# Re-homing of the first expert pair's gate/up weight units, and a later transpose of the routing weights through another PSUM bank

A Trainium2 kernel in raw Bass, reviewed for correctness before it was run.

## The reference

~~~python
import math
import jax, jax.numpy as jnp
from jax import lax
import numpy as np
D_MODEL = 1024
BATCH = 1
SEQ = 256
DEPTH = 1
N_META = 16
BLOCK = 128
PREFIX = BLOCK
N_PAD = PREFIX - N_META
ATT_HEADS = 16
ATT_KV_HEADS = 2
ATT_GROUP = ATT_HEADS // ATT_KV_HEADS
ATT_HEAD_DIM = 64
WINDOW = 128
RET_HEADS = 4
RET_KEY_DIM = 128
RET_VALUE_DIM = 256
ATT_Q_W = ATT_HEADS * ATT_HEAD_DIM
ATT_KV_W = ATT_KV_HEADS * ATT_HEAD_DIM
RET_QK_W = RET_HEADS * RET_KEY_DIM
RET_V_W = RET_HEADS * RET_VALUE_DIM
GATE_W = 2 * D_MODEL
SPLIT_POINTS = (ATT_Q_W,
                ATT_Q_W + ATT_KV_W,
                ATT_Q_W + 2 * ATT_KV_W,
                ATT_Q_W + 2 * ATT_KV_W + RET_QK_W,
                ATT_Q_W + 2 * ATT_KV_W + 2 * RET_QK_W,
                ATT_Q_W + 2 * ATT_KV_W + 2 * RET_QK_W + RET_V_W,
                ATT_Q_W + 2 * ATT_KV_W + 2 * RET_QK_W + 2 * RET_V_W)
IN_WIDTH = ATT_Q_W + 2 * ATT_KV_W + 2 * RET_QK_W + 2 * RET_V_W + GATE_W
N_EXPERTS = 32
TOP_K = 4
D_FF = 1024
SWIGLU_ALPHA = 1.702
SWIGLU_LIMIT = 7.0
MOE_BLOCK = 256
EPS = 1e-5
kernel_name = "hybrid_swa_retention_moe_meta"
def rms_norm(x, gain=None):
    xf = x.astype(jnp.float32)
    y = xf * lax.rsqrt(jnp.mean(xf * xf, axis=-1, keepdims=True) + EPS)
    if gain is not None:
        y = y * gain.astype(jnp.float32)
    return y.astype(x.dtype)
def alibi_slopes(n_heads):
    return 2.0 ** (-8.0 * jnp.arange(1, n_heads + 1, dtype=jnp.float32) / n_heads)
def sliding_window_attention(q, k, v, sinks):
    b, l = q.shape[:2]
    nb = l // BLOCK
    qb = q.reshape(b, nb, BLOCK, ATT_KV_HEADS, ATT_GROUP, ATT_HEAD_DIM)
    kb = k.reshape(b, nb, BLOCK, ATT_KV_HEADS, ATT_HEAD_DIM)
    vb = v.reshape(b, nb, BLOCK, ATT_KV_HEADS, ATT_HEAD_DIM)
    pad_prev = ((0, 0), (1, 0), (0, 0), (0, 0), (0, 0))
    k_band = jnp.concatenate([jnp.pad(kb[:, :-1], pad_prev), kb], axis=2)
    v_band = jnp.concatenate([jnp.pad(vb[:, :-1], pad_prev), vb], axis=2)
    k_meta = k[:, N_PAD:PREFIX]
    v_meta = v[:, N_PAD:PREFIX]
    meta_pos = jnp.arange(N_PAD, PREFIX)
    q_pos = jnp.arange(l).reshape(nb, BLOCK)
    slopes = alibi_slopes(ATT_HEADS).reshape(ATT_KV_HEADS, ATT_GROUP)
    sink = sinks.astype(jnp.float32).reshape(ATT_KV_HEADS, ATT_GROUP)
    scale = ATT_HEAD_DIM ** -0.5
    def one_block(args):
        q_blk, kb_blk, vb_blk, qp = args
        kp = jnp.concatenate([qp - BLOCK, qp])
        d_band = qp[:, None] - kp[None, :]
        ok_band = (d_band >= 0) & (d_band < WINDOW) & (kp[None, :] >= PREFIX)
        d_meta = qp[:, None] - meta_pos[None, :]
        ok_meta = d_meta >= 0
        dist = jnp.abs(jnp.concatenate([d_meta, d_band], axis=1)).astype(jnp.float32)
        ok = jnp.concatenate([ok_meta, ok_band], axis=1)
        keys = jnp.concatenate([k_meta, kb_blk], axis=1)
        vals = jnp.concatenate([v_meta, vb_blk], axis=1)
        s = jnp.einsum('bqhgd,bkhd->bhgqk', q_blk, keys).astype(jnp.float32) * scale
        s = s - slopes[:, :, None, None] * dist
        s = jnp.where(ok, s, -jnp.inf)
        sink_col = jnp.broadcast_to(sink[None, :, :, None, None], s.shape[:-1] + (1,))
        p = jax.nn.softmax(jnp.concatenate([s, sink_col], axis=-1), axis=-1)[..., :-1]
        return jnp.einsum('bhgqk,bkhd->bqhgd', p.astype(vals.dtype), vals)
    out = lax.map(one_block, (jnp.moveaxis(qb, 1, 0), jnp.moveaxis(k_band, 1, 0),
                              jnp.moveaxis(v_band, 1, 0), q_pos))
    return jnp.moveaxis(out, 0, 1).reshape(b, l, ATT_Q_W)
def chunkwise_retention(q, k, v):
    out_dtype = q.dtype
    q, k, v = (a.astype(jnp.float32) for a in (q, k, v))
    b, l = q.shape[:2]
    nc = l // BLOCK
    log_g = jnp.log1p(-(2.0 ** (-5.0 - jnp.arange(RET_HEADS, dtype=jnp.float32))))
    idx = jnp.arange(BLOCK, dtype=jnp.float32)
    diff = idx[:, None] - idx[None, :]
    decay_intra = jnp.where(diff >= 0, jnp.exp(log_g[:, None, None] * jnp.maximum(diff, 0.0)), 0.0)
    decay_in = jnp.exp(log_g[None, :] * (idx[:, None] + 1.0))
    decay_out = jnp.exp(log_g[None, :] * (BLOCK - 1.0 - idx[:, None]))
    decay_chunk = jnp.exp(log_g * BLOCK)
    qc = q.reshape(b, nc, BLOCK, RET_HEADS, RET_KEY_DIM)
    kc = k.reshape(b, nc, BLOCK, RET_HEADS, RET_KEY_DIM)
    vc = v.reshape(b, nc, BLOCK, RET_HEADS, RET_VALUE_DIM)
    s = jnp.einsum('bnqhd,bnkhd->bnhqk', qc, kc) * decay_intra
    intra = jnp.einsum('bnhqk,bnkhe->bnqhe', s, vc)
    kv = jnp.einsum('bnkhd,bnkhe->bnhde', kc * decay_out[None, None, :, :, None], vc)
    def step(state, kv_n):
        return state * decay_chunk[:, None, None] + kv_n, state
    init = jnp.zeros((b, RET_HEADS, RET_KEY_DIM, RET_VALUE_DIM), jnp.float32)
    _, prev = lax.scan(step, init, jnp.moveaxis(kv, 1, 0))
    prev = jnp.moveaxis(prev, 0, 1)
    cross = jnp.einsum('bnqhd,bnhde->bnqhe', qc, prev) * decay_in[None, None, :, :, None]
    return (intra + cross).reshape(b, l, RET_HEADS, RET_VALUE_DIM).astype(out_dtype)
def moe_ffn(u, w_router, b_router, w_gate_up, b_gate_up, w_down, b_down):
    shape = u.shape
    t = u.reshape(-1, D_MODEL)
    n = t.shape[0]
    logits = (t @ w_router + b_router).astype(jnp.float32)
    top_logit, top_idx = lax.top_k(logits, TOP_K)
    top_w = jax.nn.softmax(top_logit, axis=-1)
    e_flat = top_idx.reshape(-1)
    tok_flat = jnp.repeat(jnp.arange(n, dtype=jnp.int32), TOP_K)
    w_flat = top_w.reshape(-1)
    order = jnp.argsort(e_flat)
    e_sorted = e_flat[order]
    counts = jnp.bincount(e_flat, length=N_EXPERTS)
    padded = (counts + MOE_BLOCK - 1) // MOE_BLOCK * MOE_BLOCK
    start = jnp.cumsum(counts) - counts
    pend = jnp.cumsum(padded)
    pstart = pend - padded
    dest = pstart[e_sorted] + jnp.arange(n * TOP_K) - start[e_sorted]
    n_rows = (-(-(n * TOP_K) // MOE_BLOCK) + N_EXPERTS) * MOE_BLOCK
    n_blocks = n_rows // MOE_BLOCK
    row_tok = jnp.full((n_rows,), n, jnp.int32).at[dest].set(tok_flat[order])
    row_w = jnp.zeros((n_rows,), jnp.float32).at[dest].set(w_flat[order])
    block_expert = jnp.minimum(
        jnp.searchsorted(pend, jnp.arange(n_blocks) * MOE_BLOCK, side='right'), N_EXPERTS - 1)
    t_pad = jnp.concatenate([t, jnp.zeros((1, D_MODEL), t.dtype)], axis=0)
    def expert_block(args):
        rows, e = args
        xb = t_pad[rows]
        gu = xb @ w_gate_up[e] + b_gate_up[e]
        gate, up = jnp.split(gu, 2, axis=-1)
        gate = jnp.minimum(gate, SWIGLU_LIMIT)
        up = jnp.clip(up, -SWIGLU_LIMIT, SWIGLU_LIMIT)
        act = (up + 1.0) * gate * jax.nn.sigmoid(SWIGLU_ALPHA * gate)
        return act @ w_down[e] + b_down[e]
    out = lax.map(expert_block, (row_tok.reshape(n_blocks, MOE_BLOCK), block_expert))
    out = out.reshape(n_rows, D_MODEL) * row_w[:, None].astype(out.dtype)
    y = jnp.zeros((n + 1, D_MODEL), out.dtype).at[row_tok].add(out)[:n]
    return y.reshape(shape)
def setup_inputs(seed: int = 0) -> dict:
    key = jax.random.key(seed)
    ks = jax.random.split(key, 20)
    f32 = jnp.float32
    nrm = lambda k, s, sc: jax.random.normal(k, s, f32) * sc
    return {
        "x": nrm(ks[0], (BATCH, SEQ, D_MODEL), 1.0),
        "meta_tokens": nrm(ks[1], (N_META, D_MODEL), 1.0),
        "mix_norm_gain": 1.0 + nrm(ks[2], (DEPTH, D_MODEL), 0.02),
        "w_in": nrm(ks[3], (DEPTH, D_MODEL, IN_WIDTH), D_MODEL ** -0.5),
        "q_norm_gain": 1.0 + nrm(ks[4], (DEPTH, ATT_HEAD_DIM), 0.02),
        "k_norm_gain": 1.0 + nrm(ks[5], (DEPTH, ATT_HEAD_DIM), 0.02),
        "attn_sinks": nrm(ks[6], (DEPTH, ATT_HEADS), 0.5),
        "w_attn_branch": nrm(ks[7], (DEPTH, ATT_Q_W, D_MODEL), ATT_Q_W ** -0.5),
        "w_ret_branch": nrm(ks[8], (DEPTH, RET_V_W, D_MODEL), RET_V_W ** -0.5),
        "w_out": nrm(ks[9], (DEPTH, D_MODEL, D_MODEL), D_MODEL ** -0.5),
        "ffn_norm_gain": 1.0 + nrm(ks[10], (DEPTH, D_MODEL), 0.02),
        "w_router": nrm(ks[11], (DEPTH, D_MODEL, N_EXPERTS), D_MODEL ** -0.5),
        "b_router": nrm(ks[12], (DEPTH, N_EXPERTS), 0.01),
        "w_gate_up": nrm(ks[13], (DEPTH, N_EXPERTS, D_MODEL, 2 * D_FF), D_MODEL ** -0.5),
        "b_gate_up": nrm(ks[14], (DEPTH, N_EXPERTS, 2 * D_FF), 0.01),
        "w_down": nrm(ks[15], (DEPTH, N_EXPERTS, D_FF, D_MODEL), D_FF ** -0.5),
        "b_down": nrm(ks[16], (DEPTH, N_EXPERTS, D_MODEL), 0.01),
    }
def reference(x, meta_tokens, mix_norm_gain, w_in, q_norm_gain, k_norm_gain, attn_sinks,
              w_attn_branch, w_ret_branch, w_out, ffn_norm_gain, w_router, b_router,
              w_gate_up, b_gate_up, w_down, b_down):
    b = x.shape[0]
    h = jnp.concatenate([
        jnp.zeros((b, N_PAD, D_MODEL), x.dtype),
        jnp.broadcast_to(meta_tokens.astype(x.dtype)[None], (b, N_META, D_MODEL)),
        x], axis=1)
    l = h.shape[1]
    occupied = (jnp.arange(l) >= N_PAD)[None, :, None, None]
    for layer in range(DEPTH):
        u = rms_norm(h, mix_norm_gain[layer])
        proj = u @ w_in[layer]
        aq, ak, av, rq, rk, rv, rg, gates = jnp.split(proj, SPLIT_POINTS, axis=-1)
        aq = rms_norm(aq.reshape(b, l, ATT_HEADS, ATT_HEAD_DIM), q_norm_gain[layer])
        ak = rms_norm(ak.reshape(b, l, ATT_KV_HEADS, ATT_HEAD_DIM), k_norm_gain[layer])
        av = av.reshape(b, l, ATT_KV_HEADS, ATT_HEAD_DIM)
        y_att = sliding_window_attention(aq, ak, av, attn_sinks[layer])
        rq = rq.reshape(b, l, RET_HEADS, RET_KEY_DIM)
        rk = jnp.where(occupied, rk.reshape(b, l, RET_HEADS, RET_KEY_DIM), 0.0).astype(rq.dtype) * (RET_KEY_DIM ** -0.5)
        rv = rv.reshape(b, l, RET_HEADS, RET_VALUE_DIM)
        y_ret = rms_norm(chunkwise_retention(rq, rk, rv)).reshape(b, l, RET_V_W) * jax.nn.silu(rg)
        g_att, g_ret = jnp.split(jax.nn.sigmoid(gates), 2, axis=-1)
        merged = g_att * (y_att @ w_attn_branch[layer]) + g_ret * (y_ret @ w_ret_branch[layer])
        h = h + merged @ w_out[layer]
        if layer == DEPTH - 1:
            h = h[:, PREFIX:]
        h = h + moe_ffn(rms_norm(h, ffn_norm_gain[layer]), w_router[layer], b_router[layer],
                        w_gate_up[layer], b_gate_up[layer], w_down[layer], b_down[layer])
    return h
_drawn_inputs = setup_inputs
def setup_inputs(seed=0):
    import zlib
    import numpy as np
    out = dict(_drawn_inputs(seed))
    spreads = {}
    factors = {'q_norm_gain': 6.981,
     'k_norm_gain': 4.021,
     'b_router': 3.115,
     'b_gate_up': 8.0,
     'b_down': 8.0}
    for name, (base, spread) in spreads.items():
        noise = np.random.default_rng([zlib.crc32(name.encode()), seed]).standard_normal(out[name].shape)
        drawn = base * np.exp(spread * noise) if base else spread * noise
        out[name] = __import__('jax').numpy.asarray(drawn.astype(out[name].dtype))
    for name, factor in factors.items():
        out[name] = (out[name] * factor).astype(out[name].dtype)
    return out
~~~

## The kernel before

This version passed the check below.

Parts that the change does not touch are left out, as marked.

~~~python
from contextlib import ExitStack
import numpy as np
import concourse.bass as bass
from concourse import mybir
F32 = mybir.dt.float32
I32 = mybir.dt.int32
U32 = mybir.dt.uint32
ALU = mybir.AluOpType
ACT = mybir.ActivationFunctionType
AX = mybir.AxisListType
P = 128
D = 1024
KC = D // P
META, TOK = 16, 256
ALL = META + TOK
BLK = 128
HEADS, DH = 16, 64
PAIRS = HEADS // 2
RH, RDK, RDV = 4, 128, 256
EXPERTS, TOPK, FF = 32, 4, 1024
EPS = 1e-5
ALPHA, LIMIT = 1.702, 7.0
SLOTS = 12
DOUBLES, SPARES = SLOTS // 2, 3
UCOL = 256
CAP = 64
QUARTER = 32
B1K, B2K = META + BLK, META + 2 * BLK
SCW = B1K + B2K
MASKED = -1.0e30
UNITS = (["kv"] + ["q"] * 4 + ["rq"] * 2 + ["rk"] * 2 + ["rg"] * 4 + ["ga"] * 2 + ["rv"] * 4
         + ["wa"] * 2 + ["ga", "wa"] * 2 + ["gr", "wr"] * 4 + ["out"] * 4)
NU = len(UNITS)
# ... lines 34 to 42 left out
CHUNKS = chunk_table()
AT = {c: i for i, c in enumerate(CHUNKS)}
CONST_COLS = {}
def _const_layout():
    at = 0
    for name, n in (("ones", P), ("ident", P), ("heads2", P), ("halves", 2), ("eps", 1), ("eps64", 1), ("slopes", 2 * HEADS), ("fold", EXPERTS),
                    ("tri", P), ("from_1", TOK), ("alibi", SCW), ("decay", RH * TOK), ("decay_meta", RH * TOK)):
        CONST_COLS[name] = (at, n)
        at += n
    return at
N_CONST = _const_layout()
N_CONST_EARLY = CONST_COLS["tri"][0]
PARAM_COLS = {}
def _param_layout():
    at = 0
    for name, n in (("mix_gain", KC), ("ffn_gain", KC), ("q_gain", 1), ("k_gain", 1), ("sinks", HEADS),
                    ("b_router", EXPERTS), ("w_router", KC * EXPERTS), ("b_gate_up", EXPERTS * 16)):
        PARAM_COLS[name] = (at, n)
        at += n
    return at
N_PARAM = _param_layout()
def constants():
# ... lines 65 to 69 left out
    put("ones", np.ones((P, P)))
    put("ident", np.eye(P))
    put("heads2", (p[:, None] // DH == p[None, :] // DH) * 1.0)
    put("halves", (p[:, None] // DH == np.arange(2)[None]) * 1.0)
# ... lines 74 to 77 left out
    put("slopes", np.broadcast_to(by_pair[None, None], (P, 2, PAIRS, 2)))
    put("fold", (p[:, None] % EXPERTS == np.arange(EXPERTS)[None]) * 1.0)
    put("tri", (p[:, None] < p[None, :]) * 1.0)
    put("from_1", np.broadcast_to(np.arange(1, TOK + 1)[None], (P, TOK)))
# ... lines 82 to 93 left out
def build(nc, xT, mix_w, consts, params, b_down, w_gate_up, w_down, out):
    with ExitStack() as ctx:
        def sem(name):
            return ctx.enter_context(nc.semaphore(name))
        ring = ctx.enter_context(nc.sbuf_tensor("ring", [P, SLOTS, 2048], F32))
        arena_bytes = 113280
        arena = ctx.enter_context(nc.sbuf_tensor("arena", [P, arena_bytes // 4], F32))
# ... lines 101 to 132 left out
        rt = 1024
        logits, chosen, wgt, posm = (cut(r_rq, rt + 64 * i, (2, EXPERTS)) for i in range(4))
        top8 = cut(r_rq, rt + 256, (2, 8))
        top8i = cut(r_rq, rt + 272, (2, 8)).bitcast(U32)
# ... lines 137 to 168 left out
        q_norm, q_rho, q_slope = (cut(small, 32 * i, (2, PAIRS, 2)) for i in range(3))
        v_tok = region(2)
        hit = root[:, 0:2 * TOPK * EXPERTS].rearrange("p (t r e) -> p t r e", t=2, r=TOPK)
        soft = region(40)
        s_max, s_neg, s_sink, s_esink, s_sum, s_den, s_rec = (cut(soft, 4 * i, (2, 2)) for i in range(7))
        def const(name, parts=P):
            at, n = CONST_COLS[name]
            return con[0:parts, at:at + n]
        decay_at = at_con + CONST_COLS["decay"][0]
        spare = (arena[:, end_p - 2048:end_p + 2048], arena[:, end_rg - 4096:end_rg], arena[:, decay_at:decay_at + 4096])
        assert len(spare) == SPARES and end_rg - 4096 >= at_att and decay_at + 2048 == at_con + N_CONST
        def param(name):
            at, n = PARAM_COLS[name]
            return par[:, at:at + n]
        ones, ident = const("ones"), const("ident")
        decay = const("decay").rearrange("p (h q) -> p h q", h=RH)
        decay_meta = const("decay_meta", META).rearrange("p (h q) -> p h q", h=RH)
        sinks = param("sinks").rearrange("p (j x) -> p j x", x=2)
        w_rt = param("w_router").rearrange("p (k e) -> p k e", k=KC)
        b_gu = param("b_gate_up").rearrange("p (e c) -> p e c", e=EXPERTS)
        b_gu_quarter = param("b_gate_up").rearrange("p (e c a) -> p a (e c)", e=EXPERTS, a=4)
        slopes = const("slopes").rearrange("p (b j x) -> p b j x", b=2, x=2)
        ps = ctx.enter_context(nc.psum_tensor("ps", [P, 8, 512], F32))
        PROJ, SCORE, PT_META, PT, PV = 0, 2, 4, 5, 7
        COUNT, WT, LOGIT, BIAS = 2, 3, 3, 1
        GATE, UP, DOWN, ADD, Y = 0, 2, 4, 6, 4
        folded, folded_sq = ps[:, COUNT, TOK:TOK + 2 * EXPERTS], ps[:, PROJ, 0:2]
        add_ps = ps[:, ADD:ADD + 2, :].rearrange("p b (c t) -> p b c t", t=TOK)
        landed = [sem(f"landed{i}") for i in range(SLOTS)]
        split_landed = sem("split_landed")
        spare_landed = [sem(f"spare_landed{i}") for i in range(SPARES)]
        pair_landed = [sem(f"pair_landed{i}") for i in range(DOUBLES)]
        tail_landed = [sem(f"tail_landed{i}") for i in range(2)]
        x_in = [sem("x_in0"), sem("x_in1")]
        early_in, params_in, late_in, bdown_in = sem("early_in"), sem("params_in"), sem("late_in"), sem("bdown_in")
        gained = sem("gained")
        zeros_set, bias_zeros = sem("zeros_set"), sem("bias_zeros")
        ones_set, gain_in = sem("ones_set"), sem("gain_in")
        squared = sem("squared")
        mix_stat = sem("mix_stat")
        mix_root = sem("mix_root")
        mix_r = sem("mix_r")
        proj_done, proj_read = sem("proj_done"), sem("proj_read")
        k_sq, k_stat, k_root = sem("k_sq"), sem("k_stat"), sem("k_root")
        k_ready, v_turned, v_ready = sem("k_ready"), sem("v_turned"), sem("v_ready")
        q_sq, q_stat, q_root, q_ready = sem("q_sq"), sem("q_stat"), sem("q_root"), sem("q_ready")
        scored, score_read, biased = sem("scored"), sem("score_read"), sem("biased")
        exped, prob_ready = sem("exped"), sem("prob_ready")
        turned, turn_read, att_done, att_read = sem("turned"), sem("turn_read"), sem("att_done"), sem("att_read")
# ... lines 218 to 227 left out
        h_folded, logit_folded = sem("h_folded"), sem("logit_folded")
        logit_done, top_ready, route_exp = sem("logit_done"), sem("top_ready"), sem("route_exp")
        chosen_ready, counted, pairs_ready = sem("chosen_ready"), sem("counted"), sem("pairs_ready")
        wgt_ready, wgt_turned, wgtT_ready = sem("wgt_ready"), sem("wgt_turned"), sem("wgtT_ready")
        sel_ready, selw_placed, selw_ready = sem("sel_ready"), sem("selw_placed"), sem("selw_ready")
        gu_used, dn_used, first_half = sem("gu_used"), sem("dn_used"), sem("first_half")
        bias_turned, bias_ready, added = sem("bias_turned"), sem("bias_ready"), sem("added")
        gathered, xe_ready = sem("gathered"), sem("xe_ready")
        half_gathered, half_ready = sem("half_gathered"), sem("half_ready")
        raw_copied, gu_turned, gate_read = sem("raw_copied"), sem("gu_turned"), sem("gate_read")
        up_biased, gate_ready = sem("up_biased"), sem("gate_ready")
        sig_ready, act_ready, eout_ready = sem("sig_ready"), sem("act_ready"), sem("eout_ready")
        selw_turned, selwT_ready = sem("selw_turned"), sem("selwT_ready")
        summed, stored = sem("summed"), sem("stored")
        vec_step = sem("vec_step")
        def double(d):
            return ring[:, 2 * d:2 * d + 2].rearrange("p a b -> p (a b)")
        homes = ((double(1), pair_landed[1]), (double(2), pair_landed[2]), (double(3), pair_landed[3]),
                 (spare[0], spare_landed[0]), (double(4), pair_landed[4]), (double(5), pair_landed[5]),
                 (double(0), pair_landed[0]), (spare[2], spare_landed[2]))
        def split_place(x, lo, hi):
            at = 2048 * x + lo
            return r_rv[:, at:at + hi - lo] if at < 3072 else r_gate[:, at - 3072:at - 3072 + hi - lo]
        def first_place(j):
            if j == 4:
                return spare[1], spare_landed[1], 16
            dst, arrived = homes[{0: 0, 1: 1, 2: 2, 3: 3, 5: 4, 7: 5}[j]]
            return dst, arrived, 16
        def place(m, q, odd=None):
            if isinstance(m, int):
                turn_no = 12 * m + q + 6
                dst, arrived = homes[turn_no % 8]
                return dst, arrived, 16 * (turn_no // 8 + 1)
            turn_no = 12 * odd + q + 6
            dst, arrived = homes[turn_no % 8]
            return dst, arrived, 24 * (m - odd) + 16 * (turn_no // 8 + 1)
        one_in = cut(r_p, 0, (TOK,))
        block = ctx.enter_context(nc.Block())
        @block.gpsimd
        def _(pool):
            nc.gpsimd.memset(one_in, 1.0).then_inc(ones_set, 1)
            nc.gpsimd.memset(v_meta, 0.0).then_inc(zeros_set, 1)
            nc.gpsimd.memset(b_dn, 0.0).then_inc(bias_zeros, 1)
            nc.gpsimd.memset(rv_meta, 0.0).then_inc(zeros_set, 1)
            pool.wait_ge(att_done, PAIRS)
            nc.gpsimd.memset(rs_meta, 0.0).then_inc(zeros_set, 1)
            for h in range(RH):
                pool.wait_ge(ret_sq, h + 1)
                half = sq[:, h % 2, 0:TOK]
                nc.gpsimd.tensor_tensor(half, half, sq[:, h % 2, TOK:2 * TOK], ALU.add).then_inc(ret_halved, 1)
            pool.wait_ge(rscored, RH)
# ... lines 279 to 281 left out
        def _(sp):
            for h in range(2):
                sp.dma_start(x_sb[:, 4 * h:4 * h + 4], xT[:, 4 * h:4 * h + 4]).then_inc(x_in[h], 16)
            for u in range(NU):
                if u >= SLOTS:
                    sp.wait_ge(proj_done, 2 * (u - SLOTS + 1))
                sp.dma_start(ring[:, u % SLOTS], mix_w[u]).then_inc(landed[u % SLOTS], 16)
            def gate_up_source(lap, q):
                i, x = divmod(q, 2)
                return w_gate_up[bass.ds(2 * lap + x, 1), :, :].rearrange("o (i p j) n -> (o p) i (j n)", i=4, j=2)[:, i]
            def down_source(lap, q):
                g, x = divmod(q, 2)
                return w_down[bass.ds(2 * lap + x, 1), :, :].rearrange("o (g p j) n -> (o p) g (j n)", g=2, j=4)[:, g]
            def both_experts_source(lap, j):
                i, jj = divmod(j, 2)
                return w_gate_up[2 * lap:2 * lap + 2].rearrange("o (i p j) n -> p i j o n", i=4, j=2)[:, i, jj]
            def down_both_source(lap, g, i):
                return w_down[2 * lap:2 * lap + 2].rearrange("o (g p i j) n -> p g i o (j n)", g=2, i=2, j=2)[:, g, i]
            def slot_free(m, q):
                if q >= 8:
                    sp.wait_ge(gu_used, 8 * m + q + 1)
                elif q < 4:
                    sp.wait_ge(gu_used, 8 * m + q + 5)
                else:
                    sp.wait_ge(dn_used, 4 * m + q - 7)
            def first_units():
                for j in (0, 1, 2, 3, 4, 5, 7):
                    if j < 3:
                        sp.wait_ge(proj_done, 2 * (27 + 2 * j + 1))
                    elif j < 5:
                        sp.wait_ge(proj_read, AT[("wr", KC - 1)] + 1)
                    else:
                        sp.wait_ge(proj_done, 2 * (33 + (j - 5) + 1))
                    dst, arrived, _ = first_place(j)
                    sp.dma_start(dst.rearrange("p (o n) -> p o n", o=2), both_experts_source(0, j)).then_inc(arrived, 16)
            def second_units():
                for q in range(12):
                    if q == 0:
                        sp.wait_ge(proj_done, 2 * NU)
                    elif q == 1:
                        sp.wait_ge(logit_folded, 1)
                        src = both_experts_source(0, 6)
                        for x, (lo, hi) in ((0, (0, 2048)), (1, (0, 1024)), (1, (1024, 2048))):
                            sp.dma_start(split_place(x, lo, hi), src[:, x, lo:hi]).then_inc(split_landed, 16)
                        sp.wait_ge(u2_turned, 2)
                    elif q < 6:
                        sp.wait_ge(gu_used, q - 1)
                    elif q < 8:
                        sp.wait_ge(gu_used, 2 * q - 6)
                    else:
                        slot_free(0, q)
                    dst, arrived, _ = place(0, q)
                    if q < 4:
                        sp.dma_start(dst.rearrange("p (o n) -> p o n", o=2), both_experts_source(1, q)).then_inc(arrived, 16)
                    else:
                        src = gate_up_source(1, q) if q < 8 else down_source(0, q - 8)
                        sp.dma_start(dst, src).then_inc(arrived, 16)
            def pair_units(m, odd, lap, lap_before):
                for q in range(12):
                    dst, arrived, _ = place(m, q, odd)
                    slot_free(m, q)
                    src = gate_up_source(lap, q) if q < 8 else down_source(lap_before, q - 8)
                    sp.dma_start(dst, src).then_inc(arrived, 16)
            def last_gate_up_units(m):
                for q in range(8):
                    dst, arrived, _ = place(m, q, 0)
                    slot_free(m, q)
                    sp.dma_start(dst, gate_up_source(15, q)).then_inc(arrived, 16)
            def last_down_units(m, odd, lap, first_q, pieces):
                for n in range(4):
                    dst, arrived, _ = place(m, first_q + n, odd)
                    slot_free(m, first_q + n)
                    src = down_both_source(lap, n // 2, n % 2)
                    dst = dst.rearrange("p (o n) -> p o n", o=2)
                    if n == 3 and pieces == 2:
                        for jj in range(2):
                            part = slice(jj * D, (jj + 1) * D)
                            sp.dma_start(dst[:, :, part], src[:, :, part]).then_inc(tail_landed[jj], 16)
                    else:
                        sp.dma_start(dst, src).then_inc(arrived, 16)
            first_units()
            second_units()
# ... lines 364 to 381 left out
        def _(pe):
            mm, turn = nc.tensor.matmul, nc.tensor.transpose
            def project(c):
                kind, i = CHUNKS[c]
# ... lines 386 to 397 left out
                for k in range(KC):
                    if kind == "wa":
                        rhs = attT[:, k]
                    elif kind == "wr":
                        rhs = rgT[:, k]
                    elif kind == "out":
                        rhs = merged[:, k]
                    elif kind in ("k", "v", "rk", "rv"):
                        rhs = u_sb[:, k]
                    else:
                        rhs = u_sb[:, k, META:ALL]
                    last = mm(ps[:, PROJ + half, 0:rhs.shape[-1]], w[:, k, half * P:(half + 1) * P], rhs,
                              start=(k == 0), stop=(k == KC - 1))
                last.then_inc(proj_done, 1)
            def mix_stats():
                for k in range(KC):
# ... lines 414 to 445 left out
            def turn_probs(j):
# ... lines 447 to 450 left out
                for b, at in ((0, 0), (1, B1K)):
                    o = ps[:, PT_META, b * BLK:(b + 1) * BLK]
                    turn(o, both[:, SCW + at - QUARTER:SCW + at - QUARTER + P], ident)
                    turn(o[0:QUARTER], both[:, at:at + QUARTER], ident)
                for x in range(2):
                    p_x = prob[:, j % 2, x]
                    for c, at in enumerate((META, B1K + META, B1K + META + BLK)):
                        last = turn(ps[:, PT + x, c * BLK:(c + 1) * BLK], p_x[:, at:at + BLK], ident)
                last.then_inc(turned, 1)
            def attend(j):
# ... lines 461 to 475 left out
            def turn_value(i):
# ... lines 477 to 480 left out
                t = tmp[:, i % 2]
                turn(ps[0:META, bank, 0:P], t[:, 0:META], ident)
                turn(ps[:, bank, P:2 * P], t[:, META:META + BLK], ident)
                turn(ps[:, bank, 2 * P:3 * P], t[:, META + BLK:ALL], ident).then_inc(rv_turned, 1)
            def ret_scores(h):
                if h == 0:
# ... lines 487 to 537 left out
            pe.wait_ge(proj_read, AT[("v", 0)] + 1)
            turn(ps[0:META, PT_META, 0:P], tmp[:, 1, 0:META], ident)
            mm(ps[QUARTER:QUARTER + META, PT_META, 0:P], tmp[:, 1, 0:META], ident, start=True, stop=True)
            turn(ps[:, PT, 0:P], tmp[:, 1, META:META + BLK], ident)
            turn(ps[:, PT, P:2 * P], tmp[:, 1, META + BLK:ALL], ident).then_inc(v_turned, 1)
            for j in range(PAIRS):
                project(AT[("q", j)] + 1)
# ... lines 545 to 584 left out
            def route(g):
                pe.wait_ge(u2_ready, 4 * g + 4)
                for i in range(4):
                    mm(ps[EXPERTS * i:EXPERTS * (i + 1), LOGIT, 0:TOK], w_rt[:, 4 * g + i], u2T[:, 4 * g + i],
                       start=(g == 0), stop=(g == 1), skip_group_check=True)
                pe.wait_ge(h_sq, 4 * g + 4)
                for i in range(4):
                    last = mm(ps[EXPERTS * i:EXPERTS * (i + 1), COUNT, 0:TOK], ones[:, 0:EXPERTS], hsq[:, 4 * g + i],
                              start=(g == 0), stop=(g == 1), skip_group_check=True)
                return last
# ... lines 595 to 599 left out
            def turn_tokens(t):
                for k in range(KC):
                    last = turn(ps[:, Y + 2 * t + k // 4, (k % 4) * P:(k % 4 + 1) * P], u2T[:, k, t * P:(t + 1) * P], ident)
                last.then_inc(u2_turned, 1)
            fold = const("fold")
# ... lines 605 to 611 left out
            for t in range(2):
                last = mm(folded[:, t * EXPERTS:(t + 1) * EXPERTS], part_logit[:, t * P:(t + 1) * P], fold,
                          start=True, stop=True)
            last.then_inc(logit_folded, 1)
            turn_tokens(1)
            for j in range(4):
                for a in range(4):
                    last = mm(ps[EXPERTS * a:EXPERTS * (a + 1), BIAS, j * P:(j + 1) * P],
                              ident.rearrange("p (i j) -> p j i", j=4)[:, j], b_gu_quarter[:, a], start=True, stop=True)
            last.then_inc(bias_turned, 1)
            pe.wait_ge(chosen_ready, 1)
            mm(ps[:, COUNT, 0:EXPERTS], const("tri"), chosen[:, 0], start=True, stop=True)
            mm(ps[:, COUNT, EXPERTS:2 * EXPERTS], ones, chosen[:, 0], start=True, stop=False)
            mm(ps[:, COUNT, EXPERTS:2 * EXPERTS], const("tri"), chosen[:, 1], start=False, stop=True)
            mm(ps[:, COUNT, 2 * EXPERTS:3 * EXPERTS], ones, chosen[:, 0], start=True, stop=False)
            mm(ps[:, COUNT, 2 * EXPERTS:3 * EXPERTS], ones, chosen[:, 1], start=False, stop=True).then_inc(counted, 1)
            def gather_rows(bank, k):
                for t in range(2):
# ... lines 630 to 637 left out
            def landed_unit(where):
                dst, arrived, value = where
                pe.wait_ge(arrived, value)
                return dst
            def gate_up_both(j, home, columns, bank=GATE):
                if home is None:
# ... lines 644 to 646 left out
                for b in range(4):
                    for x, half in enumerate(halves):
                        at = x * 2048 + b * 512
                        last = mm(ps[half, bank + b], columns[:, j, half], split_place(x, b * 512, b * 512 + 512) if home is None else w[:, at:at + 512], start=(j == 0), stop=(j == 7))
                last.then_inc(gu_used, 1)
            def gate_up(i, where, columns, bank=GATE):
                w = [landed_unit(where(2 * i + x)) for x in range(2)]
                for jj in range(2):
                    j = 2 * i + jj
                    for b in range(4):
                        at = jj * 2048 + b * 512
                        for x, half in enumerate(halves):
                            last = mm(ps[half, bank + b], columns[:, j, half], w[x][:, at:at + 512],
                                      start=(j == 0), stop=(j == 7))
                            if jj == 1 and b == 3:
                                last.then_inc(gu_used, 1)
            def turn_hidden(n):
                pe.wait_ge(raw_copied, 2 * n + 2)
                for c in range(16):
                    last = turn(ps[:, GATE + c // 4, (c % 4) * P:(c % 4 + 1) * P], gu_raw[:, c], ident)
                last.then_inc(gu_turned, 1)
            def turn_weighted(m):
# ... lines 669 to 671 left out
                for t in range(2):
                    last = turn(ps[:, ADD, t * P:(t + 1) * P], selw[:, t], ident)
                last.then_inc(selw_turned, 1)
            def down_step(w, g, j, b, x):
# ... lines 676 to 701 left out
                            last = mm(ps[halves[x], DOWN + b], e_act[:, k, halves[x]], w[:, at:at + 512],
                                      start=(k == 0), stop=(k == 7))
                    if b == 0 and k == 7:
                        last.then_inc(first_half, 1)
                if 1 in rows:
                    last.then_inc(dn_used, 1)
            def add_back(m, with_bias=False):
                if with_bias:
                    pe.wait_ge(bdown_in, 16)
                for b in range(4):
                    if not (isinstance(m, int) and 4 * m + b < 2):
                        pe.wait_ge(added, 4 * m + b - 1)
                    for c in range(2):
                        at = (2 * b + c) * P
                        if with_bias:
                            mm(add_ps[:, b % 2, c], b_dn[:, at:at + P], wgtT, start=True, stop=False)
                        last = mm(add_ps[:, b % 2, c], e_out[:, at:at + P], selwT, start=not with_bias, stop=True)
                    last.then_inc(summed, 1)
            def first_pair():
                pe.wait_ge(half_ready, 1)
                for j in range(7):
                    if j == 4:
                        pe.wait_ge(xe_ready, 1)
                    gate_up_both(j, first_place(j) if j != 6 else None, xeT)
                pe.wait_ge(sel_ready, 2)
                for c in range(4):
                    last = gather_rows(DOWN, c)
                last.then_inc(half_gathered, 1)
                gate_up_both(7, first_place(7), xeT)
            def second_gate_up():
                pe.wait_ge(half_ready, 2)
                for j in range(2):
                    gate_up_both(j, place(0, j), xeT_1, DOWN)
                pe.wait_ge(raw_copied, 2)
                for c in range(4, KC):
                    last = gather_rows(GATE - 1, c)
                last.then_inc(gathered, 1)
                for j in (2, 3):
                    gate_up_both(j, place(0, j), xeT_1, DOWN)
                pe.wait_ge(xe_ready, 2)
                turn_hidden(0)
                for i in (2, 3):
                    gate_up(i, lambda q: place(0, q), xeT_1, DOWN)
            def pair(m, odd=None, last_pair=False):
                if not (isinstance(m, int) and m == 0):
                    pe.wait_ge(xe_ready, m + 2)
                    pe.wait_ge(up_biased, m + 1)
                    for i in range(4):
                        gate_up(i, lambda q: place(m, q, odd), xeT)
                pe.wait_ge(act_ready, m + 1)
                if isinstance(m, int) and m == 0:
                    pe.wait_ge(raw_copied, 4)
                else:
                    pe.wait_ge(eout_ready, 2 * m)
                if last_pair:
                    down_both(landed_unit(place(m, 8, odd)), 0, 0)
# ... lines 758 to 760 left out
                    turn_weighted(m)
                    down_both(landed_unit(place(m, 11, odd)), 1, 1)
                    pe.wait_ge(selwT_ready, m + 1)
                    add_back_by_halves(m)
                    return
                else:
                    down(0, [landed_unit(place(m, 8 + x, odd)) for x in range(2)])
                    turn_hidden(m + 1)
                    down(1, [landed_unit(place(m, 10 + x, odd)) for x in range(2)])
                turn_weighted(m)
                if not last_pair:
                    pe.wait_ge(sel_ready, m + 3)
                    pe.wait_ge(gate_read, m + 2)
                    gather(GATE)
                pe.wait_ge(selwT_ready, m + 1)
                pe.wait_ge(eout_ready, 2 * m + 2)
                add_back(m, isinstance(m, int) and m == 1)
            pe.wait_ge(u2tok_ready, 2)
            pe.wait_ge(sel_ready, 1)
            for k in range(KC):
                last = gather_rows(DOWN, k)
                if k == 3:
                    last.then_inc(half_gathered, 1)
            last.then_inc(gathered, 1)
            pe.wait_ge(wgt_ready, 1)
            for t in range(2):
                last = turn(ps[0:EXPERTS, WT, t * P:(t + 1) * P], wgt[:, t], ident)
            last.then_inc(wgt_turned, 1)
            pe.wait_ge(bias_ready, 1)
            pe.wait_ge(wgtT_ready, 1)
            first_pair()
            second_gate_up()
            pe.wait_ge(pairs_ready, 1)
            over = pe.value_load(over_i[0:1, :], min_val=0, max_val=48)
            last_m = pe.compute_val(over + 14)
            pair(0)
            pair(1)
            with pe.Fori(2, last_m, 2) as m:
                pair(m, 0)
                pair(m + 1, 1)
            pair(last_m, 0, True)
            pe.wait_ge(act_ready, last_m + 2)
            pe.wait_ge(eout_ready, 2 * last_m + 2)
            for n in range(3):
                down_both(landed_unit(place(last_m + 1, n, 1)), n // 2, n % 2)
                if n == 1:
                    turn_weighted(last_m + 1)
            w = place(last_m + 1, 3, 1)[0]
            for jj in range(2):
                pe.wait_ge(tail_landed[jj], 16)
                down_both(w, 1, 1, (jj,))
            pe.wait_ge(selwT_ready, last_m + 2)
            add_back_by_halves(last_m + 1)
        @block.scalar
        def _(act):
            A = nc.scalar.activation
# ... lines 817 to 829 left out
            def query(j):
                c = AT[("q", j)]
                act.wait_ge(proj_done, c + 1)
                if j >= 2:
                    act.wait_ge(q_stat, j - 1)
# ... lines 835 to 840 left out
            act.wait_ge(bias_zeros, 1)
            act.dma_start(b_dn[0:EXPERTS], b_down).then_inc(bdown_in, 16)
            query(0)
            act.wait_ge(mix_stat, 2)
# ... lines 845 to 921 left out
            act.wait_ge(logit_done, 1)
            A(part_sq, ps[:, COUNT, 0:TOK], ACT.Copy).then_inc(parts_read, 1)
            act.wait_ge(h_folded, 1)
            A(root_tok, folded_sq, ACT.Sqrt, bias=const("eps"),
              scale=1.0 / D).then_inc(h_root, 1)
            act.wait_ge(top_ready, 1)
            for t in range(2):
                A(wgt[:, t], logits[:, t], ACT.Exp, bias=neg_top[:, t:t + 1]).then_inc(route_exp, 1)
            act.wait_ge(h_r, 1)
            for t in range(2):
# ... lines 932 to 935 left out
            act.wait_ge(bias_turned, 1)
            A(b_gu.rearrange("p e (c j) -> p e c j", j=4), ps[:, BIAS].rearrange("p (j e c) -> p e c j", j=4, c=4),
              ACT.Copy).then_inc(bias_ready, 1)
            act.wait_ge(wgt_turned, 1)
            act.wait_ge(bias_zeros, 2)
            A(wgtT[0:EXPERTS], ps[0:EXPERTS, WT, 0:TOK], ACT.Copy).then_inc(wgtT_ready, 1)
            def raw_gate(n, bank=GATE):
                act.wait_ge(gu_used, 8 * n + 8)
                A(gu_raw[:, 0:8].rearrange("p (g j) f -> p g j f", g=2),
                  ps[:, bank:bank + 2].rearrange("p g (f j) -> p g j f", j=4), ACT.Copy).then_inc(raw_copied, 1)
# ... lines 946 to 978 left out
        def _(dve):
            V = nc.vector
# ... lines 981 to 993 left out
            dve.wait_ge(mix_r, 1)
            def evict(c, dst):
                n = dst.shape[-1]
                dve.wait_ge(proj_done, c + 1)
                V.tensor_tensor(dst, ps[:, PROJ + c % 2, 0:n], r_mix[:, ALL - n:ALL], ALU.mult).then_inc(proj_read, 1)
            evict(0, tmp[:, 0, 0:ALL])
            evict(1, tmp[:, 1, 0:ALL])
# ... lines 1001 to 1082 left out
            def merge(c):
                kind, i = CHUNKS[c]
                b = ps[:, PROJ + c % 2, 0:TOK]
                if kind in ("ga", "gr"):
                    if i >= 4 or kind == "gr":
                        evict(c, gate_sb[:, i % 4])
                elif kind == "wa":
                    dve.wait_ge(gate_sig, i + 1)
                    dve.wait_ge(proj_done, c + 1)
                    V.tensor_tensor(merged[:, i], b, gate_sb[:, i % 4], ALU.mult).then_inc(proj_read, 1)
                elif kind == "wr":
                    dve.wait_ge(gate_sig, KC + i + 1)
                    dve.wait_ge(proj_done, c + 1)
                    gated = tmp[:, (i + 1) % 2, 0:TOK]
                    link(V.tensor_tensor(gated, b, gate_sb[:, i % 4], ALU.mult))
                    V.tensor_tensor(merged[:, i], merged[:, i], gated, ALU.add).then_inc(proj_read, 1)
                elif kind == "out":
                    dve.wait_ge(proj_done, c + 1)
                    h = x_sb[:, i, META:ALL]
                    V.tensor_tensor(h, h, b, ALU.add).then_inc(proj_read, 1)
# ... lines 1103 to 1114 left out
            dve.wait_ge(logit_done, 1)
            V.tensor_copy(part_logit, ps[:, LOGIT, 0:TOK]).then_inc(logit_read, 1)
            dve.wait_ge(h_root, 1)
            V.reciprocal(r_tok, root_tok).then_inc(h_r, 1)
            dve.wait_ge(h_r, 1)
            dve.wait_ge(logit_folded, 1)
            for t in range(2):
                last = V.scalar_tensor_tensor(logits[:, t], folded[:, t * EXPERTS:(t + 1) * EXPERTS], r_tok[:, t:t + 1],
                                              param("b_router"), ALU.mult, ALU.add)
            link(last)
# ... lines 1125 to 1131 left out
            link(V.tensor_scalar(top8f, top8i, 1.0, None, ALU.add))
            i32 = const("from_1")[:, 0:EXPERTS].rearrange("p (a b e) -> p a b e", a=1, b=1)
            link(V.tensor_tensor(hit, i32.to_broadcast([P, 2, TOPK, EXPERTS]),
                                 top8f[:, :, 0:TOPK].rearrange("p t (r o) -> p t r o", o=1).to_broadcast(
                                     [P, 2, TOPK, EXPERTS]), ALU.is_equal))
            link(V.tensor_tensor(hit[:, :, 0:2], hit[:, :, 0:2], hit[:, :, 2:4], ALU.add))
            V.tensor_tensor(chosen, hit[:, :, 0], hit[:, :, 1], ALU.add).then_inc(chosen_ready, 1)
# ... lines 1139 to 1166 left out
            def hidden(n, lap, raw=GATE):
# ... lines 1168 to 1170 left out
                def biased(out, bank, half, sem_read, sem_value):
# ... lines 1172 to 1178 left out
                    dve.wait_ge(sem_read, sem_value)
                dve.wait_ge(gu_used, 8 * n + 8)
                V.tensor_copy(gu_raw[:, 8:16].rearrange("p (g j) f -> p g j f", g=2),
                              ps[:, raw + 2:raw + 4].rearrange("p g (f j) -> p g j f", j=4)).then_inc(raw_copied, 1)
# ... lines 1183 to 1210 left out
            V.tensor_scalar(wgt[:, 0], wgt[:, 0], wrec[:, 0:1], None, ALU.mult)
            V.tensor_scalar(wgt[:, 1], wgt[:, 1], wrec[:, 1:2], None, ALU.mult).then_inc(wgt_ready, 1)
            link(V.tensor_reduce(n_max, ps[:, COUNT, 2 * EXPERTS:3 * EXPERTS], AX.X, ALU.max))
            link(V.tensor_scalar(n_over, n_max, float(CAP), 16.0, ALU.is_gt, ALU.mult))
# ... lines 1215 to 1225 left out
            last_m = dve.compute_val(over + 14)
            dve.wait_ge(wgt_ready, 1)
            dve.wait_ge(bias_ready, 1)
            select(1, 0)
# ... lines 1230 to 1256 left out
def kernel(**inputs):
# ... lines 1258 to 1274 left out
    params = np.concatenate([
        by_feature(a["mix_norm_gain"][0]), by_feature(a["ffn_norm_gain"][0]),
        np.tile(a["q_norm_gain"][0], 2)[:, None], np.tile(a["k_norm_gain"][0], 2)[:, None],
# ... lines 1278 to 1287 left out
    args = [nc.dram_tensor(f"in_{k}", v.shape, F32, kind="ExternalInput").ap() for k, v in arrays.items()]
    out = nc.dram_tensor("out", (P, KC, TOK), F32, kind="ExternalOutput").ap()
# ... lines 1290 to 1294 left out
~~~

## The change

The change puts the first pair's gate/up units 0 to 5 into the rotating `homes` in order and leaves the one-off `spare[1]` to unit 7, which is used last. The second lap can then refill each home after exactly one more `gu_used`, so two special cases disappear. The transpose of the routing weights leaves the critical path before `first_pair`: it runs after seven gate/up units. Its result goes to bank 6, so it no longer occupies a bank that the first pair's gate/up accumulation needs.

~~~diff
--- before.py
+++ after.py
@@ -189,9 +189,9 @@
         b_gu_quarter = param("b_gate_up").rearrange("p (e c a) -> p a (e c)", e=EXPERTS, a=4)
         slopes = const("slopes").rearrange("p (b j x) -> p b j x", b=2, x=2)
         ps = ctx.enter_context(nc.psum_tensor("ps", [P, 8, 512], F32))
         PROJ, SCORE, PT_META, PT, PV = 0, 2, 4, 5, 7
-        COUNT, WT, LOGIT, BIAS = 2, 3, 3, 1
+        COUNT, WT, LOGIT, BIAS = 2, 6, 3, 1
         GATE, UP, DOWN, ADD, Y = 0, 2, 4, 6, 4
         folded, folded_sq = ps[:, COUNT, TOK:TOK + 2 * EXPERTS], ps[:, PROJ, 0:2]
         add_ps = ps[:, ADD:ADD + 2, :].rearrange("p b (c t) -> p b c t", t=TOK)
         landed = [sem(f"landed{i}") for i in range(SLOTS)]
@@ -248,11 +248,11 @@
         def split_place(x, lo, hi):
             at = 2048 * x + lo
             return r_rv[:, at:at + hi - lo] if at < 3072 else r_gate[:, at - 3072:at - 3072 + hi - lo]
         def first_place(j):
-            if j == 4:
+            if j == 7:
                 return spare[1], spare_landed[1], 16
-            dst, arrived = homes[{0: 0, 1: 1, 2: 2, 3: 3, 5: 4, 7: 5}[j]]
+            dst, arrived = homes[j]
             return dst, arrived, 16
         def place(m, q, odd=None):
             if isinstance(m, int):
                 turn_no = 12 * m + q + 6
@@ -304,15 +304,15 @@
                     sp.wait_ge(gu_used, 8 * m + q + 5)
                 else:
                     sp.wait_ge(dn_used, 4 * m + q - 7)
             def first_units():
-                for j in (0, 1, 2, 3, 4, 5, 7):
+                for j in (0, 1, 2, 3, 7, 4, 5):
                     if j < 3:
                         sp.wait_ge(proj_done, 2 * (27 + 2 * j + 1))
-                    elif j < 5:
+                    elif j in (3, 7):
                         sp.wait_ge(proj_read, AT[("wr", KC - 1)] + 1)
                     else:
-                        sp.wait_ge(proj_done, 2 * (33 + (j - 5) + 1))
+                        sp.wait_ge(proj_done, 2 * (33 + (j - 4) + 1))
                     dst, arrived, _ = first_place(j)
                     sp.dma_start(dst.rearrange("p (o n) -> p o n", o=2), both_experts_source(0, j)).then_inc(arrived, 16)
             def second_units():
                 for q in range(12):
@@ -323,12 +323,10 @@
                         src = both_experts_source(0, 6)
                         for x, (lo, hi) in ((0, (0, 2048)), (1, (0, 1024)), (1, (1024, 2048))):
                             sp.dma_start(split_place(x, lo, hi), src[:, x, lo:hi]).then_inc(split_landed, 16)
                         sp.wait_ge(u2_turned, 2)
-                    elif q < 6:
+                    elif q < 8:
                         sp.wait_ge(gu_used, q - 1)
-                    elif q < 8:
-                        sp.wait_ge(gu_used, 2 * q - 6)
                     else:
                         slot_free(0, q)
                     dst, arrived, _ = place(0, q)
                     if q < 4:
@@ -722,15 +720,20 @@
                 for j in range(7):
                     if j == 4:
                         pe.wait_ge(xe_ready, 1)
                     gate_up_both(j, first_place(j) if j != 6 else None, xeT)
+                pe.wait_ge(wgt_ready, 1)
+                for t in range(2):
+                    last = turn(ps[0:EXPERTS, WT, t * P:(t + 1) * P], wgt[:, t], ident)
+                last.then_inc(wgt_turned, 1)
                 pe.wait_ge(sel_ready, 2)
                 for c in range(4):
                     last = gather_rows(DOWN, c)
                 last.then_inc(half_gathered, 1)
                 gate_up_both(7, first_place(7), xeT)
             def second_gate_up():
                 pe.wait_ge(half_ready, 2)
+                pe.wait_ge(wgtT_ready, 1)
                 for j in range(2):
                     gate_up_both(j, place(0, j), xeT_1, DOWN)
                 pe.wait_ge(raw_copied, 2)
                 for c in range(4, KC):
@@ -781,14 +784,9 @@
                 last = gather_rows(DOWN, k)
                 if k == 3:
                     last.then_inc(half_gathered, 1)
             last.then_inc(gathered, 1)
-            pe.wait_ge(wgt_ready, 1)
-            for t in range(2):
-                last = turn(ps[0:EXPERTS, WT, t * P:(t + 1) * P], wgt[:, t], ident)
-            last.then_inc(wgt_turned, 1)
             pe.wait_ge(bias_ready, 1)
-            pe.wait_ge(wgtT_ready, 1)
             first_pair()
             second_gate_up()
             pe.wait_ge(pairs_ready, 1)
             over = pe.value_load(over_i[0:1, :], min_val=0, max_val=48)
~~~

## The check

The check is the build for the chip, then a run in the instruction-level simulator with its race detector on. The run must end, and the outputs must be finite and agree with the reference within bounds. The ways it can end:

A. it passes
B. a data race: two accesses to the same memory (SBUF, PSUM or DRAM) that nothing orders, a PSUM bank conflict among them
C. a semaphore race: a wait that different increments can meet, or an increment or clear that is not ordered with a wait and can change what the wait sees
D. deadlock or hang: instructions wait on each other for ever, whether the build finds the cycle, the simulator stops, or the run times out
E. NaN or inf turns up in an output or on the way
F. wrong values: finite, but they differ from the reference by more than the check allows
G. a read of memory that was never written or still holds another tile's data, or an access out of bounds
H. the build refuses the kernel: no space, an operand or instruction that the hardware rules do not allow, or a check of the builder such as low-precision accumulation
I. the chip stops the program with an error

## The review, before the run

**Ring slots reloaded by `first_units` (least trusted).** `UNITS` has 37 entries: kv is 0, the gr/wr pairs are 25 to 32, and out is 33 to 36. Unit u sits in slot u % 12. A slot is free once its unit's two chunks are projected, as the loader states: `sp.wait_ge(proj_done, 2 * (u - SLOTS + 1))`. Unit u is therefore finished at `proj_done` 2(u+1).

`double(d)` covers slots 2d and 2d+1. The required waits against the coded ones are:
- j=0, double(1), slots 2 and 3, units 26 and 27: needs 56, waits 56.
- j=1, double(2), units 28 and 29: needs 60, waits 60.
- j=2, double(3), units 30 and 31: needs 64, waits 64.
- j=4, now `homes[4]` = double(4), slots 8 and 9, units 32 and 33: needs 68, and `2 * (33 + (j - 4) + 1)` gives 68.
- j=5, now `homes[5]` = double(5), slots 10 and 11, units 34 and 35: needs 72, and the same formula gives 70.

The old code had j=5 and j=7 on these two homes, so `j - 5` was 0 and 2. That difference was also the step in ring units between the doubles. With j=4 and j=5 the difference is 0 and 1, but a double still holds two units.

At `proj_done` = 70 only units 0 to 34 are finished. Chunks 70 and 71 still have to read slot 11 as `w[:, k, half * P:(half + 1) * P]` for the out projection. SP may already issue the DMA of gate/up unit 5 over slots 10 and 11.

No other line orders the two. The earlier waits in the loop are weaker (`proj_read` for the last wr chunk, then 68). The `2 * NU` wait in `second_units` comes after this DMA is issued. PE does not wait for unit 5 before projecting. The write and the PE reads of slot 11 are therefore unordered, and the detector should report them. If the bytes landed early, the out projection would also be wrong.

**Other homes and semaphore values.** j=3 and j=7 use spares 0 and 1 behind the same `proj_read` wait, and the tuple `j in (3, 7)` matches the new mapping. Each landing semaphore receives 16 in this lap. `place(0, 2)` is turn 8, so it expects 32 on `pair_landed[1]`, which is consistent.

**Second-lap refills.** q=2 to 7 use homes 0 to 5, last read by j=0 to 5. `gu_used >= q - 1` is 1 to 6, exactly one past each reader. Dropping the `2 * q - 6` branch is right.

**Lifetime of `spare[1]`.** It is now read at j=7 rather than j=4. Nothing shown writes it in that interval, but the arena map is partly omitted, so a small doubt remains.

**Bank 6 for WT.** Token transposes for t=1 used banks 6 and 7, and PE waits `u2tok_ready` 2 first. Gate/up of the first pair stays in banks 0 to 3. The gathers start at bank 4, and eight 128-column blocks per selection should not reach bank 6. `second_gate_up` writes banks 4 to 7 only after `pe.wait_ge(wgtT_ready, 1)`, so ScalarE's read is ordered. The transposed value is complete before `add_back` uses it.

**Deadlock.** `bias_ready` comes before ScalarE's wait on `wgt_turned`. `wgt_ready` on VectorE does not need the transpose. The remaining risk is that ScalarE makes the first `xe_ready` after `wgtT_ready`, which would now form a cycle. Those lines are not shown. Such a hang would come after the projection phase, so the slot 11 conflict would appear first.

**Shapes and build.** Transpose shapes, dtypes and DMA views are unchanged, and nothing new is allocated.

Chances: A 4%, B 86%, C 1%, D 4%, E 0.5%, F 3%, G 1%, H 0.3%, I 0.2%.

Forecast: B

## The result

The version failed with a data race.

~~~text
RaceCondition: Single-core race (core 0)
WRITE(ring) without proper synchronization with prior op READ(ring) which is PE instruction #813, but this WRITE is only synchronized with PE instructions through #812. The current op is SDMA packets on HWDGE queue of SP (qSPDynamicHW) engines 0,1,2,3,4,5,6,7,8,9,10,11,12,13,14,15 (#45 on engine 0).
Prior Instruction I-1534 :  PE Matmult wait:S[proj_read]>=69 out=[dt.float32@ps_set:[[4096, 128], [1, 256]]] in=[dt.float32@arena_set+2176:[[28320, 128], [1, 256]], dt.float32@ring_set+22528:[[24576, 128], [1, 128]]] start_tensor_calc=True stop_tensor_calc=False tile_size=(128, 128) tile_position=(0, 0) 
Current Instruction I-148 :  SP DMACopy wait:S[proj_done]>=70 out=[dt.float32@ring_set+20480:[[24576, 128], [2048, 2], [1, 2048]]] in=[dt.float32@in_w_gate_up_set+1050624:[[4096, 128], [2097152, 2], [1, 2048]]] queue=qSPDynamicHW mode=Copy oob_is_err=True cce_op=AluOpType.bypass single_packet=False ant_dge_precooked=True  update:S[pair_landed5]+=16
~~~

## The repair

A later version passed the same check. Against the failing version:

~~~diff
--- before.py
+++ after.py
@@ -305,19 +305,19 @@
                 else:
                     sp.wait_ge(dn_used, 4 * m + q - 7)
             def first_units():
                 for j in (0, 1, 2, 3, 7, 4, 5):
                     if j < 3:
                         sp.wait_ge(proj_done, 2 * (27 + 2 * j + 1))
                     elif j in (3, 7):
                         sp.wait_ge(proj_read, AT[("wr", KC - 1)] + 1)
                     else:
-                        sp.wait_ge(proj_done, 2 * (33 + (j - 4) + 1))
+                        sp.wait_ge(proj_done, 2 * (33 + 2 * (j - 4) + 1))
                     dst, arrived, _ = first_place(j)
                     sp.dma_start(dst.rearrange("p (o n) -> p o n", o=2), both_experts_source(0, j)).then_inc(arrived, 16)
             def second_units():
                 for q in range(12):
                     if q == 0:
                         sp.wait_ge(proj_done, 2 * NU)
                     elif q == 1:
                         sp.wait_ge(logit_folded, 1)
                         src = both_experts_source(0, 6)
~~~

## Why

**The fault.** `first_units` reloads ring slots with the first gate/up units once the mixing projection has finished with them. The change moved unit 4 to `homes[4]` and unit 5 to `homes[5]`, that is double(4) and double(5), and rewrote the wait as `sp.wait_ge(proj_done, 2 * (33 + (j - 4) + 1))`.

A double is two slots: `ring[:, 2 * d:2 * d + 2]`. Unit u of `UNITS` sits in slot `u % SLOTS`, and the loader treats it as finished at `proj_done` 2(u+1). Double(4) is slots 8 and 9, whose last mixing units are 32 and 33. It needs 68, and j=4 gives 68. Double(5) is slots 10 and 11, with units 34 and 35. It needs 72, but j=5 gives 70, one unit short.

The version before was right because these two homes then belonged to j=5 and j=7. There `2 * (33 + (j - 5) + 1)` gave 68 and 72, since the two j values differ by 2, the number of units in a double. With adjacent j the same form of expression advances by one unit only.

**How the message comes about.**
- The current instruction is the DMA for j=5. It waits `S[proj_done]>=70` and writes at `ring_set+20480`, which is slot 10 (10 × 2048), over two slots.
- Its source offset 1050624 is 2 × 524288 + 2048, that is i=2, jj=1, so j=5. It updates `pair_landed5`.
- The prior read is at `ring_set+22528`, slot 11 (11 × 2048), columns 0 to 127, with `start_tensor_calc=True`. That is half 0, k=0 of unit 35, chunk 70 counting from zero. Its `S[proj_read]>=69` fits: bank `PROJ` must be freed by chunk 68.
- The value 70 is reached by the last matmul of chunk 69, which is PE #812. The next matmul, #813, is the first of chunk 70. This is the "only synchronized with PE instructions through #812" of the message.

No earlier wait in the SP queue helps: the preceding ones are `proj_read` for the last wr chunk and `proj_done` 68. The wait for `2 * NU` comes only in `second_units`, after this DMA has been issued. PE does not wait for unit 5 to land before it finishes the out projection.

**The repair.** One line changes: `2 * (33 + 2 * (j - 4) + 1)`. It gives 68 for j=4 and 72 for j=5. At 72 the matmuls of chunks 70 and 71, the last readers of slot 11, have completed. This cures the ordering itself and does not merely quiet the detector: the DMA is now issued only after the last read of the bytes it overwrites.

All the rest of the change stands in the later version, which passed: unit 7 in `spare[1]`, the single `gu_used` rule for q from 2 to 7, and the routing-weight transpose in bank 6 after seven gate/up units. None of it caused this failure, and the delayed transpose did not deadlock in the later version's run.

**Not settled.** The failing run stopped on the race. Whether the overwrite would have landed early enough to change values in the simulator is not shown.

## On a chip

It can do harm on a chip: the out projection of unit 35 may read gate/up weights in place of its own, which would give wrong values that depend on timing, with nothing in the code to stop it. This rests on the code and on the Trainium skill's page "DMA: Bandwidth & Descriptors", which says that the only semaphore wait before a DMA is the one on the issuing sequencer; no chip run is shown.

## The review in hindsight

The review named the cause and chose the right letter. The deciding step was to list, for each reload, the slots of the double, the last mixing units in them, and the count needed against the count coded: "needs 72, and the same formula gives 70". It also explained why the old expression worked: j=5 and j=7 differ by two, which is the number of units in a double.

It predicted the conflicting read correctly as chunks 70 and 71 on slot 11, and closed the later waits by noting that `2 * NU` is issued after this DMA.

The small doubts it kept, on `spare[1]`, bank 6 and a possible cycle through `wgtT_ready`, were settled, as far as this check reaches, by the later version, which keeps those parts and passes.

## What to carry to other kernels

When a loop index is remapped to buffers, recompute every wait written as a function of that index; an expression that was right for indices 5 and 7 may be short for 4 and 5. For each reuse, write down which bytes are overwritten, who reads them last, and the semaphore value after that read, then compare it with the coded wait. Where one buffer spans several ring slots that each hold a unit of their own, the wait must cover the last unit in it, so where the index steps by one over adjacent buffers, the count needed advances by the number of slots per buffer times the increments per unit: here 2 × 2 = 4, where the failing line advanced by 2.
